# A change to a kernel

A Trainium2 kernel in raw Bass. Each change is traced through the code before it is run; then its result is given, and at the end why.

## The inputs

From the reference program:

~~~python
D_MODEL = 2048
BATCH = 1
SEQ = 256
DEPTH = 2
GRID_W = 64
CTX_LEN = 256
HD = 64
H_A = 8
D_A = H_A * HD
H_B = 12
HKV_B = 4
D_B = H_B * HD
KV_B = HKV_B * HD
H_C = 6
NOPE_C = 128
ROPE_DIM = 64
QK_C = NOPE_C + ROPE_DIM
V_C = 128
D_C = H_C * V_C
Q_LORA = 768
KV_LORA = 512
D_MIX = D_A + D_B + D_C
N_IN = 3 * D_A + D_B + 2 * KV_B + Q_LORA + KV_LORA + ROPE_DIM + D_MIX
NA_ROWS = 8
NA_COLS = 16
SW_WINDOW = 128
SW_BLOCK = 128
Q_BLOCK = 128
ROPE_BASE = 10000.0
ADA_SCALE = 0.5
EPS = 1e-6
NEG_INF = -1e30
DEPTH_2 = 1
N_META = 16
POOL_WIDTH = D_MODEL
POOL_WINDOWS = (2, 4, 8, 16)
N_POOL_GROUPS = len(POOL_WINDOWS)
POOL_GROUP = POOL_WIDTH // N_POOL_GROUPS
CONV_WIDTH = D_MODEL
CONV_K = 3
N_BRANCHES = 2
FFN_HIDDEN = ((8 * D_MODEL // 3 + 255) // 256) * 256
IN_PROJ_WIDTH = POOL_WIDTH + 3 * CONV_WIDTH + N_BRANCHES * D_MODEL
_drawn_inputs = setup_inputs
def setup_inputs(seed=0):
    out = dict(first_inputs(seed))
    for name, value in second_inputs(seed + 1).items():
        if name != "x":
            out[name + "_2"] = value
    return out
def setup_inputs(seed=0):
    import zlib
    import numpy as np
    out = dict(_drawn_inputs(seed))
    spreads = {}
    factors = {'norm_w': 8.0,
     'b_ada': 8.0,
     'qn_a': 8.0,
     'kn_a': 8.0,
     'rpb_a': 8.0,
     'qn_b': 8.0,
     'kn_b': 8.0,
     'sink_b': 8.0,
     'qa_norm': 8.0,
     'kva_norm': 8.0,
     'w_qb': 3.327,
     'qn_c': 8.0,
     'kn_c': 8.0,
     'norm_mix_g_2': 2.993,
     'b_gate_2': 8.0,
     'pool_scale_2': 47.021,
     'norm_ffn_g_2': 20.173,
     'norm_final_g_2': 7.772}
    for name, (base, spread) in spreads.items():
        noise = np.random.default_rng([zlib.crc32(name.encode()), seed]).standard_normal(out[name].shape)
        drawn = base * np.exp(spread * noise) if base else spread * noise
        out[name] = __import__('jax').numpy.asarray(drawn.astype(out[name].dtype))
    for name, factor in factors.items():
        out[name] = (out[name] * factor).astype(out[name].dtype)
    return out
~~~

## The kernel

This version passes the check below. Parts that the changes do not touch are left out, as marked.

~~~python
import concourse.bass as bass
import numpy as np
from concourse import mybir
F32 = mybir.dt.float32
F32R = mybir.dt.float32r
ALU = mybir.AluOpType
ACT = mybir.ActivationFunctionType
AXX = mybir.AxisListType.X
P = 128
D = 2048
DT = D // P
L = 256
DEPTH = 2
# ... lines 14 to 28 left out
CH = 1024
RAW = 4
RING = 3
LEAD = 2
# ... lines 33 to 35 left out
T_QN, T_KN, T_VC, T_QR, T_KVHI = 0, 6, 12, 18, 22
T_KR = (21, 26, 27)
T_AROW_C = 22
def table(fields):
    at, out = 0, {}
# ... lines 41 to 44 left out
CONST, NCONST = table([
    ("ident", P), ("band", 5 * P), ("cols", GRID_W), ("cos", 2 * HD), ("sin", 2 * HD), ("mean", 1), ("sum4", 2),
# ... lines 47 to 56 left out
    def up(self, *keys):
        self.n += self.step
        for k in keys:
            self.table[k if isinstance(k, tuple) else (k,)] = self.n
        return self.sem, self.step
    def at(self, *key):
        return self.sem, self.table[key] if Sig.known else 0
# ... lines 64 to 66 left out
    def then_inc(self, sem, step):
        return self
    def wait_ge(self, sem, n):
        return self
    def emit(self, *args, **kwargs):
        return self
    matmul = transpose = activation = tensor_tensor = tensor_scalar = scalar_tensor_tensor = emit
    tensor_copy = tensor_reduce = tensor_tensor_reduce = reciprocal = memset = dma_start = emit
class Group:
    def __init__(self, kind, layer, index, kt, width, cols, n, x, pieces, source, ready=None):
        self.kind, self.layer, self.index, self.kt, self.width, self.cols = kind, layer, index, kt, width, cols
# ... lines 78 to 84 stand in the diff
def layer_groups(l):
    qa, ka, va = 0, 512, 1024
    qb, kb, vb = 1536, 2304, 2560
    cq, ckv, kpe, z = 2816, 3584, 4096, 4160
    nq = L if l else 2 * L
# ... lines 90 to 96 left out
    for kind, cols, tt in (("ckv", cols_of(ckv, 512), tk), ("cq0", cols_of(cq, 512), tq),
                           ("cq1", cols_of(cq + 512, 256) + hb[8:], tq),
                           ("kvb", cols_of(kb, 256) + cols_of(vb, 256), tk), ("qb", hb[:8], tq),
                           ("ka", cols_of(ka, 512), tk), ("qa", cols_of(qa, 512), tq),
                           ("va", cols_of(va, 512), tk)):
        first.append(Group(kind, l, 0, DT, 512, cols, P * tt, "h", tt + 2, "w_in"))
    for i in range(3):
        c = [(h * QK_C + a, h * QK_C + a + HD) for h in (2 * i, 2 * i + 1) for a in range(0, QK_C, HD)]
        second.append(Group("wqb", l, i, 6, 384, c, nq, "cq", tq + 2, "w_qb", "cq" if i == 0 else None))
# ... lines 106 to 108 left out
    for i in range(4):
        third.append(Group("wout", l, i, DT, 512, [(512 * i, 512 * i + 512)], nq, "y", 4, "w_out",
# ... lines 111 to 138 left out
class Slot:
    def __init__(self, kind, layer, s, tile, stream, qt, streams):
        self.kind, self.layer, self.s, self.tile, self.stream, self.qt = kind, layer, s, tile, stream, qt
        self.nk = 256 if stream else 512
# ... lines 143 to 146 left out
def slots_of(kind, l):
    streams = 1 if l else 2
    out = []
    for t in range({"B": 6, "A": 4, "C": 3}[kind]):
# ... lines 151 to 154 left out
class Plan:
    def __init__(self):
        self.steps, self.splits, self.groups, self.loads = [], [], [], []
        self.pending, self.turn, self.owner = [], 0, {0: None, 4: None}
        self.queue, self.at = [], 0
# ... lines 160 to 169 left out
    def enqueue(self, groups):
        for g in groups:
            g.id, g.m0 = len(self.groups), len(self.queue)
            self.groups.append(g)
            self.queue += [(g, c) for c in range(g.nch)]
    def gemm(self, groups):
        for g in groups:
# ... lines 177 to 182 stand in the diff
            for c in range(g.nch):
                if g.ready in ("h", "hn_mix", "hn_ffn", "cq"):
                    upto = min(g.kt, 2 * c + 4)
                    for k in range(made, upto):
                        self.add("make", g, k)
                    made = upto
                if g.kind == "wqb" and (g.index == 1 or g.index == 2 and c == 0):
                    self.add("make_kv", g.layer, 3 * (g.index - 1) + c)
# ... lines 191 to 197 stand in the diff
            self.pending = [(g, p) for p in range(g.pieces)]
    def flush(self):
        for p in self.pending:
            self.add("evac", *p)
        self.pending = []
    def ada(self, g, c):
        self.add("ada", g, c, len(self.loads))
        self.loads.append(("ada", g, c))
def make_plan():
    pl = Plan()
    every = []
    layers = [layer_groups(l) for l in range(DEPTH)]
# ... lines 210 to 224 left out
    for _ in range(LEAD):
# ... lines 226 to 230 left out
    def ada_some(n, upto):
        ada_turn()
        for _ in range(n):
            if nada[0] < upto * 8 and not full:
# ... lines 235 to 239 left out
    for l, (first, second, third) in enumerate(layers):
        upto = 20 if l == 0 else 24
        pl.add("layer", l)
# ... lines 243 to 245 left out
        pl.turn, pl.owner = 0, {0: None, 4: None}
        per = 2 if l == 0 else 1
        for kind in "BA":
            slots = slots_of(kind, l)
            for s in range(len(slots) + 4):
                pl.add("att", kind, l, slots, s)
                ada_some(per, upto)
        ada_some(-nada[0] % 8, upto)
# ... lines 254 to 259 left out
        pl.turn, pl.owner = 0, {0: None, 4: None}
        slots = slots_of("C", l)
        left = upto * 8 - nada[0]
        per = -(-left // len(slots)) + 1
        for s in range(len(slots) + 4):
            pl.add("att", "C", l, slots, s)
            ada_some(per, upto)
        while nada[0] < upto * 8:
            ada_some(8, upto)
# ... lines 269 to 283 left out
def build(nc, d):
    pl = make_plan()
# ... lines 286 to 291 left out
    a_ev, v_ev, p_ev, e_ev = sig("a_ev"), sig("v_ev"), sig("p_ev"), sig("e_ev")
    scored, turned, valued = sig("scored"), sig("turned"), sig("valued")
    maxed, normed, v_copied, a_copied, exped = (sig(n) for n in ("maxed", "normed", "v_copied", "a_copied", "exped"))
# ... lines 295 to 301 left out
    by_engine = {"PE": (used, ada_used, e_ev, scored, turned, valued), "AC": (hi, a_ev, a_copied, exped, y_hi),
                 "VE": (lo, v_ev, maxed, normed, v_copied, y_made, y_lo), "PO": (p_ev,)}
    place = [(nc.sbuf_base + 63) // 64 * 64]
    def region(nbytes):
        at = place[0]
        place[0] += (nbytes + 31) // 32 * 32
        assert place[0] <= nc.sbuf_usable_end, (place[0], nc.sbuf_usable_end)
        return at
    def sb(name, shape, dt, at):
        return nc.alloc_sbuf_tensor_at("sb_" + name, list(shape), dt, offset=at)
    def own(name, shape, dt=F32):
        return sb(name, shape, dt, region(4 * int(np.prod(shape[1:]))))
# ... lines 314 to 319 left out
    nsink = own("nsink", [P, 2 * H_B])
    stat = own("stat", [P, 4, 2, 4])
    ssq = own("ssq", [P, 8, 8])
    rq = own("rq", [P, 4, 4])
    sk = own("sk", [P, 4])
# ... lines 325 to 330 stand in the diff
    HB = 16 * TB
    HH = sb("hi", [P, DT, 512], F32R, block)
    HL = sb("lo", [P, DT, 512], F32R, block + HB)
    HF = sb("hi_f", [P, DT, 512], F32, block)
    LF = sb("lo_f", [P, DT, 512], F32, block + HB)
    bias = [sb(f"bias{t}", [P, 9, 256], F32, block + t * HB + 10 * TB) for t in range(2)]
    t_at = block + 2 * HB
    T = sb("T", [P, 32, 512], F32, t_at)
    TR = sb("T_r", [P, 32, 512], F32R, t_at)
    VB = sb("vb", [P, 4, 256], F32, t_at + T_VB * TB)
    VA = sb("va", [P, 4, 512], F32, t_at + T_VA * TB)
    VC = sb("vc", [P, 4, 768], F32, t_at + T_VC * TB)
    KP = sb("kp", [P, 4, HD], F32, t_at + 32 * TB)
    s_at = t_at + 32 * TB + 1024
    SC = sb("scr", [P, 12, 512], F32, s_at)
    PB = sb("p", [P, 2, 2, 512], F32, s_at)
    PT0 = sb("pt", [P, 2, 4, 256], F32, s_at + 4 * TB)
    PTC = sb("ptc", [P, 2, 2, 256], F32, s_at + 8 * TB)
    ZB = sb("zb", [P, 2, 512], F32, s_at + 10 * TB)
    NB = DT * N2 * 4
    PH = sb("pooled_hi", [P, DT, N2], F32R, block)
    PL = sb("pooled_lo", [P, DT, N2], F32R, block + NB)
    CHI = sb("conv_hi", [P, DT, N2], F32R, block + 2 * NB)
    CLO = sb("conv_lo", [P, DT, N2], F32R, block + 3 * NB)
    YA = sb("ya", [P, DT, N2], F32, block + 4 * NB)
    G4 = sb("g4", [P, 4, N2], F32, block + 5 * NB)
    FH = sb("ffn_hi", [P, FT, N2], F32R, block)
    FL = sb("ffn_lo", [P, FT, N2], F32R, block + FT * N2 * 4)
    hn_at = block + 2 * FT * N2 * 4
    NH = sb("hn_hi", [P, DT, N2], F32R, hn_at)
    NL = sb("hn_lo", [P, DT, N2], F32R, hn_at + NB)
# ... lines 362 to 364 left out
    RES = sb("res", [P, DT, N2], F32, res_at)
    T2 = sb("tmp2", [P, 8, N2 + 16], F32, block + 3 * NB)
    T3 = sb("tmp3", [P, 4, N2], F32, t3_at)
    T4 = sb("tmp4", [P, 4, N2], F32, hn_at)
    CV = sb("cv", [P, 4, N2 + 2], F32, block + 5 * NB)
    PS = nc.alloc_psum_tensor("ps", [P, 8, 512], F32)
    def C(name, rows=P):
# ... lines 372 to 376 left out
    ident = C("ident")
# ... lines 378 to 381 left out
    def mask_of(t, h):
        if t.stream:
            return zero256
        if t.kind == "A":
            return two(bias[t.qt][:, 2 * t.tile + h, :], (8 - 2 * t.tile - h) * 256)
        if t.kind == "B":
            return two(const[:, band0:band0 + 256], 384) if t.qt else const[:, band0 + 128:band0 + 640]
        return two(zero256, 0)
    x_of = {"h": (HH, HL, 0), "y": (HH, HL, 0), "cq": (HH[:, 10:16, :], HL[:, 10:16, :], 0),
# ... lines 391 to 396 stand in the diff
        if t.layer and t.tile % 2:
            return (LF if h else HF)[:, 0:4, 256:512]
        return PT0[:, h, :, :]
    def arow_of(g):
        if g < ADA_FIRST:
            return SC[:, 11, :]
        return T[:, T_AROW_C, :] if adaphase[g] == "C" else HF[:, 15, :]
# ... lines 404 to 411 left out
    drains = {"z": "a", "kpe": "a", "ckv": "av", "cq0": "av", "cq1": "av", "kvb": "av", "qb": "av", "ka": "av",
              "qa": "av", "va": "av", "wqb": "av", "wkvb": "av", "wout": "v", "u": "a", "gc": "a", "ya": "v", "v": "v",
# ... lines 414 to 436 left out
    def sync_engine(SP):
        SP.dma_start(param[:, :], d["param"]).then_inc(*param_in.up("in"))
        for n, what in enumerate(pl.loads):
            s = n % RAW
            if n >= RAW:
# ... lines 442 to 444 left out
                else:
                    SP.wait_ge(*lo.at(was[0].id, was[1]))
            width = CH
            if what[0] != "ada":
                g, c = what
                width = min(g.kpc, g.kt - c * g.kpc) * g.width
# ... lines 451 to 454 left out
    def tensor_engine(PE):
        def ada_chunk(g, c, n):
# ... lines 457 to 461 left out
            for j in range(2):
                k = 2 * c + j
                t = 32 * (k % 4)
                mm = PE.matmul(PS[t:t + 32, ada_bank(g), :], cond[:, k, :], raw[:, n % RAW, 512 * j:512 * j + 512],
                               start=k < 4, stop=k >= 12, tile_position=(0, t))
            mm.then_inc(*ada_used.up((g, c)))
        def ada_turn(g):
            PE.wait_ge(*a_ev.at("arow", g))
            for m in range(4):
                mm = PE.matmul(PS[:, ada_bank(g), 2 * m:2 * m + 2], arow_of(g)[:, m * P:(m + 1) * P], C("sum4"),
                               start=True, stop=True)
            mm.then_inc(*e_ev.up(("ada", g)))
        def mean(tag, buf, first, last, *keys):
            n, bank = squares_of(tag)[2:4]
            for t, a, w in token_tiles(n):
                mm = PE.matmul(PS[0:w, bank, t:t + 1], buf[:, a:a + w], C("mean"), start=first and t == 0, stop=last,
                               skip_group_check=True)
            mm.then_inc(*e_ev.up(*keys))
        def rstd_rows(tag):
            n, bank = squares_of(tag)[2:4]
            PE.wait_ge(*v_ev.at("recip", tag))
            for t, a, w in token_tiles(n):
                mm = PE.matmul(PS[:, bank, a:a + w], ssq[0:w, 0, t:t + 1].to_broadcast([w, P]), ident[0:w, 0:w],
                               start=True, stop=True)
            mm.then_inc(*e_ev.up(("rows", tag)))
        def ready(g, k):
            if g.ready == "h":
                PE.wait_ge(*v_ev.at("h", g.layer, k))
            elif g.ready == "cq":
                PE.wait_ge(*v_ev.at("cq_lo", g.layer, k))
            elif g.ready == "ckv":
                PE.wait_ge(*v_ev.at("ckv_lo", g.layer, k))
            elif g.ready == "y" and k == 0:
                PE.wait_ge(*y_lo.at("C", g.layer, 2, 0 if g.layer else 1, 1))
            elif g.ready in ("hn_mix", "hn_ffn"):
                PE.wait_ge(*v_ev.at(g.ready, k))
            elif g.ready == "pooled":
                PE.wait_ge(*v_ev.at("pooled", 4 * g.index + k))
            elif g.ready in ("conv", "mixed"):
# ... lines 501 to 513 stand in the diff
                xh, xl, off = x_of[g.x]
# ... lines 515 to 520 stand in the diff
                    for t in range(g.n // P):
                        o = PS[:, g.base + t, 0:g.width]
                        xt = slice(P * t, P * t + P)
                        PE.matmul(o, xh[:, k, xt], wh, start=k == 0, stop=False)
                        PE.matmul(o, xh[:, k, xt], wl, start=False, stop=False)
                        mm = PE.matmul(o, xl[:, k, xt], wh, start=False, stop=k == g.kt - 1)
                else:
                    for t in range(g.width // P):
                        o = PS[:, g.base + t, 0:g.n]
# ... lines 530 to 533 left out
                        mm = PE.matmul(o, wlo[:, s, w], xh[:, k, cols], start=False, stop=k == g.kt - 1)
            mm.then_inc(*used.up((g.id, c), *([("done", g.id)] if c == g.nch - 1 else [])))
        def evac(g, p):
            l = g.layer
            if g.kind == "kpe":
                if p == 0:
                    PE.wait_ge(*a_ev.at("kpt", l))
                    for t in range(4):
                        mm = PE.transpose(PS[:, g.base, t * P:(t + 1) * P], SC[:, 7, t * P:(t + 1) * P], ident)
                    mm.then_inc(*e_ev.up(("kpt", l)))
            elif g.kind in X_KINDS and g.kind != "va":
# ... lines 545 to 549 left out
                key = (g.id, t)
                PE.wait_ge(*a_ev.at("read", *key))
                PE.wait_ge(*v_ev.at("made", *key))
                if g.kind == "wkvb":
                    PE.wait_ge(*p_ev.at("roped", *key))
                b = g.base + t
                if g.kind in ("wqb", "wkvb"):
                    step = QK_C if g.kind == "wqb" else P
                    for h in range(2):
                        PE.transpose(PS[:, b, h * P:h * P + P], q[:, step * h:step * h + P], ident)
                    mm = PE.transpose(PS[:, b, 2 * P:3 * P], r[:, 0:P], ident)
                else:
                    for i in range(2 if g.kind == "kvb" else 4):
                        mm = PE.transpose(PS[:, b, i * P:i * P + P], q[:, i * P:i * P + P], ident)
                mm.then_inc(*e_ev.up(("pb", *key)))
            elif g.kind in ("wout", "wo", "down"):
                tag = {"wout": l, "wo": "wo", "down": "down"}[g.kind]
                k = 4 * g.index + p
                acc, bufs, _, bank, npool = squares_of(tag)
                if k == npool:
                    PE.wait_ge(*p_ev.at("sq", tag, npool - 1))
                    PE.wait_ge(*v_ev.at("free", before_last(g).id))
# ... lines 572 to 575 left out
        def before_last(g):
            return pl.groups[g.id - 1]
        def att(kind, l, slots, s):
            if s < len(slots):
                t = slots[s]
                if s >= 2:
                    PE.wait_ge(*maxed.at(kind, l, s - 2, 1))
                q, k = {"A": (T_QA + t.tile, T_KA + t.tile), "B": (T_QB + t.tile, T_KB + t.tile // 3),
                        "C": (None, None)}[kind]
                for h in range(2):
                    o = PS[:, 2 * (s % 2) + h, 0:t.nk]
                    half = slice(64 * h, 64 * h + 64)
                    qs, ks = slice(t.q0, t.q0 + P), slice(t.k0, t.k0 + t.nk)
                    if kind == "C":
                        head = 2 * t.tile + h
                        PE.matmul(o, T[:, T_QN + head, qs], T[:, T_KN + head, ks], start=True, stop=True,
                                  skip_group_check=True)
                        mm = PE.matmul(o, T[half, T_QR + t.tile, qs], T[half, T_KR[t.tile], ks], start=False, stop=True,
                                       tile_position=(64 * h, 0), skip_group_check=True)
                    else:
# ... lines 596 to 611 stand in the diff
                PE.wait_ge(*a_copied.at(kind, l, s - 3))
                bank = O_BANK
                if t.stream == 0 or kind == "C":
                    prior = o_prior(t)
                    if prior is not None:
                        PE.wait_ge(*y_made.at(kind, l, *prior))
                kts = (2, 3) if t.stream else (0, 1, 2, 3)
                if kind == "C":
                    for h in range(2):
                        a = P * (2 * t.tile + h)
                        for i, kt in enumerate(kts):
                            mm = PE.matmul(PS[:, bank, 256 * h:256 * h + 256], VC[:, kt, a:a + P], pt_of(t, h)[:, i, :],
                                           start=i == 0, stop=i == len(kts) - 1)
                else:
                    v, a = (VA, P * t.tile) if kind == "A" else (VB, P * (t.tile // 3))
                    for i, kt in enumerate(kts):
                        for h in range(2):
                            o = PS[64 * h:64 * h + 64, bank, 256 * t.stream:256 * t.stream + 256]
                            mm = PE.matmul(o, v[:, kt, a + 64 * h:a + 64 * h + 64], pt_of(t, h)[:, i, :], start=i == 0,
                                           stop=i == len(kts) - 1)
                mm.then_inc(*valued.up((kind, l, t.tile, t.stream)))
        for st in pl.steps:
# ... lines 634 to 643 left out
            elif st[0] == "mean":
                PE.wait_ge(*p_ev.at("sq", "x", DT - 1))
                PE.wait_ge(*const_in.at("in"))
                mean("x", squares_of("x")[0], True, True, ("msq", "x", DT - 1))
            elif st[0] == "layer":
# ... lines 649 to 663 left out
    def o_prior(t):
        if t.stream:
            return (t.tile, 0)
        return (t.tile - 1, 0 if t.layer else 1) if t.tile else None
# ... lines 668 to 679 left out
    def scalar_engine(AC):
        def split(m):
            g, c, n = pl.splits[m]
            s, r = m % RING, n % RAW
            width = min(g.kpc, g.kt - c * g.kpc) * g.width
            AC.wait_ge(*raw_in[r].at(n))
            if m >= RING:
                was = pl.splits[m - RING]
                AC.wait_ge(*used.at(was[0].id, was[1]))
            AC.activation(whi[:, s, 0:width], raw[:, r, 0:width], ACT.Copy).then_inc(*hi.up((g.id, c)))
# ... lines 690 to 694 left out
        def square(tag, k):
# ... lines 696 to 700 left out
            if k >= 3:
                if k - 2 < npool:
                    AC.wait_ge(*p_ev.at("sq", tag, k - 2))
# ... lines 704 to 715 left out
        def make_h(l, k):
# ... lines 717 to 725 left out
            if k == 0 and l:
                AC.wait_ge(*used.at("done", layer_last[l - 1].id))
# ... lines 728 to 732 left out
        def evac(g, p):
            l, gid = g.layer, g.id
            if p == 0:
                AC.wait_ge(*used.at("done", gid))
            if g.kind == "z":
# ... lines 738 to 740 left out
                AC.activation(SC[:, 8 + p, 0:g.n], PS[:, g.base + p, 0:g.n], ACT.Silu).then_inc(
# ... lines 742 to 744 left out
            elif g.kind == "va":
                if p < 4:
                    AC.activation(VA[:, p, :], PS[:, g.base + p, :], ACT.Copy).then_inc(
# ... lines 748 to 757 left out
            elif g.kind == "u":
# ... lines 759 to 763 left out
                AC.activation(T2[:, 4 * (p % 2), 16:16 + N2], PS[:, g.base + p, 0:N2], ACT.Copy).then_inc(
# ... lines 765 to 767 left out
            elif g.kind == "gc":
# ... lines 769 to 772 left out
                ins.then_inc(*a_ev.up(("gc", g.index), ("free", gid)))
# ... lines 774 to 784 left out
            elif g.kind == "gbr":
# ... lines 786 to 790 left out
                ins.then_inc(*a_ev.up(("gbr", g.index), ("free", gid)))
# ... lines 792 to 795 left out
            elif g.kind == "ffn":
# ... lines 797 to 801 left out
                AC.activation(T3[:, 2 + p, 0:L], PS[:, g.base + p, 0:L], ACT.Silu).then_inc(
# ... lines 803 to 805 left out
        def kpe(g, p):
            l = g.layer
            if p == 0:
                AC.activation(SC[:, 7, :], PS[:, g.base, :], ACT.Copy).then_inc(*a_ev.up(("kpt", l)))
                AC.wait_ge(*e_ev.at("kpt", l))
            t = p
            AC.activation(SC[:, 5, t * HD:(t + 1) * HD], PS[:, g.base, t * P:t * P + HD], ACT.Copy).then_inc(
                *a_ev.up(("kp", l, t)))
            AC.activation(SC[:, 5, 256 + t * HD:256 + (t + 1) * HD], PS[:, g.base, t * P:t * P + HD], ACT.Square,
                          accum_out=sk[:, t:t + 1]).then_inc(
                *a_ev.up(("sk", l, t), *([("free", g.id)] if t == 3 else [])))
        squared = {}
        def heads(g, p):
            l, nt = g.layer, g.n // P
            if p < nt:
                t = p
                key = (g.id, t)
                sq = SC[:, t % 2, :]
                src = PS[:, g.base + t, :]
# ... lines 825 to 837 left out
                elif g.kind == "wqb":
# ... lines 839 to 849 left out
                if g.kind not in ("ckv", "cq0"):
                    n = heads_at[g.kind][1] if g.kind in heads_at else 2
                    d_ = HD if g.kind in heads_at else QK_C
                    j = 1 + (g.id * 4 + t) % 6
                    AC.wait_ge(*v_ev.at("ss", *key))
                    AC.activation(ssq[:, j, 0:n], ssq[:, j, 0:n], ACT.Sqrt, bias=C("eps"), scale=1.0 / d_).then_inc(
                        *a_ev.up(("root", *key)))
            t = p - 2
            if t >= 0:
                key = (g.id, t)
                b = PS[:, g.base + t, :]
                tok = slice(P * t, P * t + P)
                lat = t < 2
                free = [("free", g.id)] if t == nt - 1 else []
                AC.wait_ge(*e_ev.at("pb", *key))
                def out(tile, n, src, scale):
                    o = T[:, tile:tile + n, tok]
                    i = b[:, src * P:(src + n) * P].rearrange("p (a b) -> p a b", b=P)
                    if scale is None:
# ... lines 869 to 885 left out
                elif g.kind == "wqb":
# ... lines 887 to 889 left out
                ins.then_inc(*a_ev.up(("pa", *key), *free))
        def latent_roots(l):
            AC.wait_ge(*v_ev.at("rq_sum", l))
            AC.activation(rq[:, :, 0], rq[:, :, 0], ACT.Sqrt, bias=C("eps"), scale=1.0 / Q_LORA)
            AC.activation(rq[:, :, 2], rq[:, :, 2], ACT.Sqrt, bias=C("eps"), scale=1.0 / KV_LORA).then_inc(
# ... lines 895 to 900 left out
            if k == 0:
                AC.wait_ge(*v_ev.at("cq_lo", l, 5))
            AC.activation(TR[:, T_KVHI + k, :], T[:, T_CKV + k, :], ACT.Copy,
                          scale=Pm("kva_norm", 4 * l + k)).then_inc(*a_ev.up(("ckv", l, k)))
        def att(kind, l, slots, s):
# ... lines 906 to 912 stand in the diff
                    if kind == "B":
                        i = H_B * l + 2 * t.tile + h
                        ins = AC.activation(st_[:, 3:4], Pm("sink", i), ACT.Exp, bias=st_[:, 0:1])
                    ins.then_inc(*exped.up((kind, l, s, h)))
            if s >= 2 and s - 2 < len(slots):
                t = slots[s - 2]
                AC.wait_ge(*turned.at(kind, l, s - 2, 1))
                prior = pt_prior(t)
                if prior is not None:
                    AC.wait_ge(*valued.at(kind, l, prior, t.stream))
                AC.activation(pt_of(t, 1)[:, :, P * t.qt:P * t.qt + P],
                              PS[:, 5, 0:t.nk].rearrange("p (a b) -> p a b", b=P), ACT.Copy).then_inc(
                    *a_copied.up((kind, l, s - 2)))
            for t, h in finishing(kind, slots, s):
# ... lines 927 to 929 left out
        for st in pl.steps:
            if st[0] == "start":
                AC.wait_ge(*param_in.at("in"))
                AC.wait_ge(*p_ev.at("cond0"))
# ... lines 934 to 944 left out
            elif st[0] == "layer":
# ... lines 946 to 952 left out
            elif st[0] == "make":
                g, k = st[1:]
                if g.ready == "h":
                    make_h(g.layer, k)
                elif g.ready == "cq":
                    make_cq(g.layer, k)
# ... lines 959 to 962 left out
            elif st[0] == "sqrt_table":
                AC.activation(ssq[:, 7, 0:1], C("eps"), ACT.Sqrt)
# ... lines 965 to 973 left out
    def pt_prior(t):
        back = 2 if t.layer and t.stream == 0 else 1
        return t.tile - back if t.tile >= back else None
    def finishing(kind, slots, s):
        if s >= 4 and s - 4 < len(slots):
            t = slots[s - 4]
            if kind == "C":
# ... lines 981 to 983 left out
    def y_of(t, h):
        nq = L if t.layer else 2 * L
        if t.kind == "C":
            return 10 + 2 * t.tile + h, slice(256 * t.stream, 256 * t.stream + 256), h
        return (t.tile if t.kind == "A" else 4 + t.tile), slice(0, nq), t.tile % 2
    def vector_engine(VE):
        def mine(ins, *keys):
            return ins.then_inc(*v_ev.up(*keys))
        def split(m):
            g, c, n = pl.splits[m]
            s, r = m % RING, n % RAW
            width = min(g.kpc, g.kt - c * g.kpc) * g.width
            VE.wait_ge(*hi.at(g.id, c))
            VE.tensor_tensor(wlo[:, s, 0:width], raw[:, r, 0:width], whi[:, s, 0:width].bitcast(F32),
                             ALU.subtract).then_inc(*lo.up((g.id, c)))
# ... lines 999 to 1056 left out
        def evac(g, p):
            l, gid = g.layer, g.id
            if p == 0:
                VE.wait_ge(*used.at("done", gid))
            if g.kind in X_KINDS and g.kind != "va":
                heads(g, p)
            elif g.kind == "wout":
# ... lines 1064 to 1071 left out
                ins.then_inc(*v_ev.up(("x", l, k), *([("free", gid)] if p == 3 else [])))
            elif g.kind in ("wo", "down"):
                k = 4 * g.index + p
                VE.tensor_tensor(RES[:, k, META:], RES[:, k, META:], PS[:, g.base + p, 0:L], ALU.add).then_inc(
                    *v_ev.up(("x", g.kind, k), *([("free", gid)] if p == 3 else [])))
            elif g.kind == "u":
                k, w_ = 4 * g.index + p, WINDOWS[g.index]
                base = 4 * (p % 2)
# ... lines 1080 to 1092 left out
                VE.scalar_tensor_tensor(T2[:, base + 3, 0:L], T2[:, src, 16 + META:16 + N2], 1.0 / w_,
                                        T2[:, base, 16 + META:16 + N2], ALU.mult, ALU.subtract).then_inc(
                    *v_ev.up(("pool_sum", k)))
                VE.wait_ge(*a_ev.at("pooled", k))
                VE.tensor_tensor(PL[:, k, 0:L], T2[:, base + 3, 0:L], PH[:, k, 0:L].bitcast(F32), ALU.subtract).then_inc(
                    *v_ev.up(("pooled", k)))
            elif g.kind == "ya":
# ... lines 1100 to 1102 left out
                ins.then_inc(*v_ev.up(("ya", g.index), ("free", gid)))
            elif g.kind == "v":
# ... lines 1105 to 1107 left out
                ins.then_inc(*v_ev.up(("cv", g.index), ("free", gid)))
            elif g.kind == "gb":
# ... lines 1110 to 1120 left out
                VE.tensor_tensor(Y, Y, PS[:, g.base + p, 0:L], ALU.mult).then_inc(
# ... lines 1122 to 1130 left out
            elif g.kind == "mix":
# ... lines 1132 to 1137 left out
                VE.tensor_tensor(Y, PS[:, g.base + p, 0:L], G4[:, p, 0:L], ALU.mult).then_inc(
# ... lines 1139 to 1144 left out
            elif g.kind == "ffn":
# ... lines 1146 to 1150 left out
                VE.tensor_tensor(Y, T3[:, 2 + p, 0:L], PS[:, g.base + 2 + p, 0:L], ALU.mult).then_inc(
# ... lines 1152 to 1154 left out
        def heads(g, p):
            l, nt = g.layer, g.n // P
            if p < nt:
# ... lines 1158 to 1163 left out
                if t >= 3:
                    VE.wait_ge(*e_ev.at("pb", g.id, t - 3))
                if t >= 2 and g.kind == "wqb":
                    VE.wait_ge(*e_ev.at("pb", g.id, t - 2))
# ... lines 1168 to 1170 left out
                elif g.kind in heads_at:
# ... lines 1172 to 1184 left out
                    if g.kind in rope_kind and lat:
                        VE.wait_ge(*p_ev.at("swapped", *key))
# ... lines 1187 to 1191 left out
                else:
                    VE.wait_ge(*a_ev.at("sqh", *key))
                    if g.kind == "wqb":
# ... lines 1195 to 1210 left out
                        if lat:
                            VE.tensor_tensor(q3, s3, f.to_broadcast([P, 2, QK_C]), ALU.mult).then_inc(
                                *v_ev.up(("normed", *key)))
                            VE.wait_ge(*p_ev.at("swapped", *key))
# ... lines 1215 to 1242 left out
            if t >= 0:
                key = (g.id, t)
                free = [("free", g.id)] if t == nt - 1 else []
                if g.kind in ("wqb", "wkvb"):
                    VE.wait_ge(*a_ev.at("pa", *key))
                    tile = T_QR + g.index if g.kind == "wqb" else T_KR[g.index]
                    w_ = wq[:, 4 * l + 3:4 * l + 4] if g.kind == "wqb" else Pm("kn_r", l)
                    o, i = T[:, tile, P * t:P * t + P], PS[:, g.base + t, 2 * P:3 * P]
                    ins = VE.tensor_copy(o, i) if t < 2 else VE.tensor_scalar(o, i, w_, None, ALU.mult)
                    ins.then_inc(*v_ev.up(("pv", *key), *free))
                elif free:
                    v_ev.table["free", g.id] = v_ev.n
# ... lines 1255 to 1271 left out
            VE.scalar_tensor_tensor(TR[:, T_CKV + k, :], T[:, T_CKV + k, :], Pm("kva_norm", 4 * l + k),
                                    TR[:, T_KVHI + k, :].bitcast(F32), ALU.mult, ALU.subtract).then_inc(
                *v_ev.up(("ckv_lo", l, k)))
        def att(kind, l, slots, s):
            if s < len(slots):
# ... lines 1277 to 1289 stand in the diff
                t = slots[s - 1]
                for h in range(2):
                    st_ = stat[:, (s - 1) % 4, h, :]
                    VE.wait_ge(*exped.at(kind, l, s - 1, h))
                    if kind == "B":
                        VE.tensor_tensor(st_[:, 1:2], st_[:, 1:2], st_[:, 3:4], ALU.add).then_inc(*v_ev.up())
# ... lines 1296 to 1302 stand in the diff
                VE.wait_ge(*turned.at(kind, l, s - 2, 0))
                prior = pt_prior(t)
                if prior is not None:
                    VE.wait_ge(*valued.at(kind, l, prior, t.stream))
                VE.tensor_copy(pt_of(t, 0)[:, :, P * t.qt:P * t.qt + P],
                               PS[:, 4, 0:t.nk].rearrange("p (a b) -> p a b", b=P)).then_inc(
                    *v_copied.up((kind, l, s - 2)))
            done = finishing(kind, slots, s)
            for t, h in done:
                y, n, zb = y_of(t, h)
                VE.wait_ge(*valued.at(kind, l, t.tile, t.stream))
                if t.stream == 0 or kind != "C":
                    VE.wait_ge(*z_in[zb].at(l, y))
                src = PS[:, O_BANK, 256 * h:256 * h + 256] if kind == "C" else PS[:, O_BANK, n]
                ins = VE.tensor_tensor(ZB[:, zb, n], src, ZB[:, zb, n], ALU.mult)
            if done:
                ins.then_inc(*y_made.up((kind, l, t.tile, t.stream)))
            for t, h in done:
# ... lines 1321 to 1324 left out
        for st in pl.steps:
            if st[0] == "start":
                VE.wait_ge(*param_in.at("in"))
                for l in range(DEPTH):
# ... lines 1329 to 1339 left out
            elif st[0] == "layer":
# ... lines 1341 to 1345 left out
            elif st[0] == "make":
                g, k = st[1:]
                if g.ready == "h":
                    make_h(g.layer, k)
                elif g.ready == "cq":
                    make_cq(g.layer, k)
# ... lines 1352 to 1370 left out
    layer_last = [None] * DEPTH
    for g in pl.groups:
        if g.kind == "wout" and g.index == 3:
            layer_last[g.layer] = g
    def pool_engine(PO):
        def square(tag, k):
            acc, bufs, n, _, npool = squares_of(tag)
            if 1 <= k < npool:
                PO.wait_ge(*a_ev.at("sq", tag, k))
                if k > 1:
                    PO.wait_ge(*p_ev.last())
                PO.tensor_tensor(acc[:, 0:n], acc[:, 0:n], bufs[k % 2][:, 0:n], ALU.add).then_inc(*p_ev.up(("sq", tag, k)))
        def load_rope(l):
            PO.dma_start(rope[:, :, :, :].rearrange("p a b c -> p (a b c)"), d["rope"][l]).then_inc(*rope_in.up(l))
        def make_rope(l):
            PO.wait_ge(*rope_in.at(l))
            for j, name in enumerate(("cos", "sin")):
                v = rope[:, :, j, :]
                PO.tensor_tensor(v, v, C(name).unsqueeze(1).to_broadcast([P, 4, 2 * HD]), ALU.mult).then_inc(*p_ev.up())
            PO.wait_ge(*p_ev.last())
            for kind, scale in ((0, HD ** -0.5), (2, QK_C ** -0.5)):
                v = rope[:, kind, :, :]
                PO.tensor_scalar(v, v, float(scale), None, ALU.mult).then_inc(*p_ev.up(("rope", l)))
            PO.wait_ge(*p_ev.last())
        def swap(dst, src, n, kind, t, *keys):
            w_ = rope[:, kind, 1, t * HD:(t + 1) * HD].rearrange("p (b c) -> p b c", c=32)
            PO.wait_ge(*p_ev.last())
# ... lines 1398 to 1402 left out
            ins.then_inc(*p_ev.up(*keys))
        def heads(g, p):
# ... lines 1405 to 1410 left out
            if g.kind in rope_kind and t < 2:
                a, n = heads_at[g.kind]
                PO.wait_ge(*v_ev.at("normed", *key))
                swap(r[:, 0:n * HD].rearrange("p (h c) -> p h c", c=HD),
                     q[:, a:a + n * HD].rearrange("p (h c) -> p h c", c=HD), n, rope_kind[g.kind], t, ("swapped", *key))
            elif g.kind == "wqb" and t < 2:
                PO.wait_ge(*v_ev.at("normed", *key))
                swap(r[:, 0:P].rearrange("p (h c) -> p h c", c=HD),
                     q[:, 0:384].rearrange("p (h c) -> p h c", c=QK_C)[:, :, P:QK_C], 2, 2, t, ("swapped", *key))
            elif g.kind == "wkvb":
                j = 1 + (g.id * 4 + t) % 6
                PO.wait_ge(*v_ev.at("rs", *key))
                if t >= 2:
                    PO.wait_ge(*e_ev.at("pb", g.id, t - 2))
# ... lines 1425 to 1428 left out
        def kpe(g, t):
# ... lines 1430 to 1432 left out
            if t >= 2:
                PO.tensor_copy(KP[:, t, :], src).then_inc(*p_ev.up(("kp", l, t), *([("free", g.id)] if t == 3 else [])))
# ... lines 1435 to 1437 left out
            PO.tensor_tensor(KP[:, t, :], src, rope[:, 3, 0, t * HD:(t + 1) * HD], ALU.mult).then_inc(*p_ev.up())
            PO.wait_ge(*p_ev.last())
            PO.tensor_tensor(KP[:, t, :], KP[:, t, :], r, ALU.add).then_inc(*p_ev.up(("kp", l, t)))
# ... lines 1441 to 1445 left out
        def load_bias(l, t):
            PO.dma_start(bias[t][:, 0:8, :].rearrange("p a b -> p (a b)"), d["bias"][l, t]).then_inc(*bias_in[t].up(l))
            PO.memset(bias[t][:, 8, :], 0.0).then_inc(*p_ev.up())
        def mask_bias(l, t):
            PO.wait_ge(*bias_in[t].at(l))
            v = bias[t][:, 0:8, :].rearrange("p a (b c) -> p (a b) c", c=GRID_W)
            PO.tensor_tensor(v, v, C("cols").unsqueeze(1).to_broadcast([P, 4 * H_A, GRID_W]), ALU.add).then_inc(
                *p_ev.up(("bias", l, t)))
        prior = {0: None, 1: None}
        for st in pl.steps:
            if st[0] == "start":
                PO.memset(cond[:, :, :], 0.0).then_inc(*p_ev.up(("cond0",)))
# ... lines 1458 to 1464 left out
            elif st[0] == "evac":
                g, p = st[1:]
                if g.kind == "z":
                    i = 4 * g.index + p
                    PO.wait_ge(*a_ev.at("z", g.layer, i))
                    PO.dma_start(d["z"][i][:, 0:g.n], SC[:, 8 + p, 0:g.n]).then_inc(*z_out[p].up((g.layer, g.index)))
# ... lines 1471 to 1496 left out
            elif st[0] == "att":
                kind, l, slots, s = st[1:]
# ... lines 1499 to 1501 left out
                    if kind == "C" and not t.ends_tile:
# ... lines 1503 to 1562 left out
def pack(inputs):
# ... lines 1564 to 1568 left out
    for n, what in enumerate(loads):
        if what[0] == "ada":
            g, c = what[1:]
            w = f["w_ada"][g // 12]
            k0, nk, cols, width = 2 * c, 2, [(g % 12 * 512, g % 12 * 512 + 512)], 512
        else:
# ... lines 1575 to 1580 left out
            k0, nk, cols, width = c * g.kpc, min(g.kpc, g.kt - c * g.kpc), g.cols, g.width
        blk = w[k0 * P:(k0 + nk) * P].reshape(nk, P, -1)
        dst = stream[n, :, :nk * width].reshape(P, nk, width)
        at = 0
# ... lines 1585 to 1647 left out
~~~

## The check

Each version is built for the chip and then run in the instruction-level simulator with its race detector on. The run must end, and the outputs must be finite and agree with the reference within bounds. A version can fail by a data race, a semaphore race, a deadlock, NaN or inf, wrong values, a read of memory that it has not written, or a refusal by the build. The simulator fills memory that was never written with NaN and refuses most reads of bytes that still belong to an earlier tile.

## Change 1, to the kernel above

~~~diff
--- before.py
+++ after.py
@@ -78,7 +78,7 @@
         self.n, self.x, self.pieces, self.source, self.ready = n, x, pieces, source, ready
         self.kpc = CH // width
         self.nch = -(-kt // self.kpc)
-        self.base = self.before = self.id = None
+        self.base = self.before = self.after = self.id = None
 X_KINDS = ("ckv", "cq0", "cq1", "kvb", "qb", "ka", "qa", "va", "wqb", "wkvb")
 def cols_of(a, n, step=HD):
     return [(c, c + step) for c in range(a, a + n, step)]
@@ -177,6 +177,8 @@
             g.base = 4 * self.turn
             self.turn ^= 1
             g.before, self.owner[g.base] = self.owner[g.base], g
+        for g, after in zip(groups, groups[1:] + [None]):
+            g.after, g.starts = after, g is groups[0]
             done = 0
             waiting, self.pending = self.pending, []
             made = 0
@@ -191,7 +193,7 @@
                 while len(self.splits) < g.m0 + c + 1 + LEAD and self.at < len(self.queue):
                     self.split()
                 self.add("chunk", g, c)
-                upto = len(waiting) if c == g.nch - 1 else (c + 1) * len(waiting) // g.nch
+                upto = -(-(c + 1) * len(waiting) // g.nch)
                 for p in waiting[done:upto]:
                     self.add("evac", *p)
                 done = upto
@@ -325,6 +327,7 @@
     rope = own("rope", [P, 4, 2, 2 * HD])
     raw = own("raw", [P, RAW, CH])
     whi = own("whi", [P, RING, CH], F32R)
+    whi_f = sb("whi_f", [P, RING, CH], F32, place[0] - 4 * RING * CH)
     wlo = own("wlo", [P, RING, CH], F32R)
     TB = 2048
     block = region(16 * TB * 2 + 32 * TB + 1024 + 12 * TB)
@@ -391,6 +394,15 @@
             "ckv": (TR[:, T_KVHI:T_KVHI + 4, :], TR[:, T_CKV:T_CKV + 4, :], 0),
             "hn": (NH, NL, 0), "latent": (NH, NL, META), "conv": (CHI, CLO, 0),
             "mixed": (PH, PL, 0), "ffn": (FH, FL, 0)}
+    def p_of(t, h):
+        if t.s % 3 < 2:
+            return PB[:, t.s % 3, h, 0:t.nk]
+        return whi_f[:, idle_slot[t.kind, t.layer], 512 * h:512 * h + t.nk]
+    idle_slot = {}
+    for l in range(DEPTH):
+        for kinds, first_kind in (("BA", "wqb"), ("C", "wout")):
+            for kind in kinds:
+                idle_slot[kind, l] = next((g.m0 + LEAD) % RING for g in pl.groups if g.kind == first_kind and g.layer == l)
     def pt_of(t, h):
         if t.stream:
             return PTC[:, h, :, :]
@@ -501,13 +513,16 @@
                 PE.wait_ge(*v_ev.at(g.ready, k))
             elif g.ready == "ffn":
                 PE.wait_ge(*v_ev.at("ffn", k))
+        def banks_free(g):
+            if g.before is not None:
+                for e in drains[g.before.kind]:
+                    PE.wait_ge(*{"a": a_ev, "v": v_ev, "p": p_ev}[e].at("free", g.before.id))
         def chunk(g, c):
             m = g.m0 + c
             s = m % RING
             PE.wait_ge(*lo.at(g.id, c))
-            if c == 0 and g.before is not None:
-                for e in drains[g.before.kind]:
-                    PE.wait_ge(*{"a": a_ev, "v": v_ev, "p": p_ev}[e].at("free", g.before.id))
+            if c == 0 and g.starts:
+                banks_free(g)
             if g.x == "pooled":
                 xh, xl, off = PH[:, 4 * g.index:4 * g.index + 4, :], PL[:, 4 * g.index:4 * g.index + 4, :], 0
             else:
@@ -515,6 +530,8 @@
             ks = range(c * g.kpc, min(g.kt, (c + 1) * g.kpc))
             for j, k in enumerate(ks):
                 ready(g, k)
+                if k == g.kt - 1 and g.after is not None:
+                    banks_free(g.after)
                 w0 = j * g.width
                 if g.kind in X_KINDS:
                     wh, wl = whi[:, s, w0:w0 + g.width], wlo[:, s, w0:w0 + g.width]
@@ -596,16 +613,15 @@
                         mm = PE.matmul(o, T[half, q, qs], T[half, k, ks], start=True, stop=True,
                                        tile_position=(64 * h, 0))
                     mm.then_inc(*scored.up((kind, l, s, h)))
-            if 1 <= s <= len(slots):
-                t = slots[s - 1]
+            if 2 <= s < len(slots) + 2:
+                t = slots[s - 2]
                 for h in range(2):
-                    PE.wait_ge(*normed.at(kind, l, s - 1, h))
-                    if s >= 2:
-                        PE.wait_ge(*(a_copied if h else v_copied).at(kind, l, s - 2))
+                    PE.wait_ge(*normed.at(kind, l, s - 2, h))
+                    if s >= 3:
+                        PE.wait_ge(*(a_copied if h else v_copied).at(kind, l, s - 3))
                     for kt in range(t.nk // P):
-                        mm = PE.transpose(PS[:, 4 + h, kt * P:kt * P + P], PB[:, (s - 1) % 2, h, kt * P:kt * P + P],
-                                          ident)
-                    mm.then_inc(*turned.up((kind, l, s - 1, h)))
+                        mm = PE.transpose(PS[:, 4 + h, kt * P:kt * P + P], p_of(t, h)[:, kt * P:kt * P + P], ident)
+                    mm.then_inc(*turned.up((kind, l, s - 2, h)))
             if s >= 3 and s - 3 < len(slots) and slots[s - 3].ends_stream:
                 t = slots[s - 3]
                 PE.wait_ge(*v_copied.at(kind, l, s - 3))
@@ -906,7 +922,7 @@
             if s < len(slots):
                 t = slots[s]
                 for h in range(2):
-                    p_ = PB[:, s % 2, h, 0:t.nk]
+                    p_ = p_of(t, h)
                     st_ = stat[:, s % 4, h, :]
                     AC.wait_ge(*maxed.at(kind, l, s, h))
                     ins = AC.activation(p_, p_, ACT.Exp, bias=st_[:, 0:1], scale=-1.0, accum_out=st_[:, 1:2])
@@ -1277,13 +1293,13 @@
                 t = slots[s]
                 for h in range(2):
                     VE.wait_ge(*scored.at(kind, l, s, h))
-                    if s >= 2:
-                        VE.wait_ge(*turned.at(kind, l, s - 2, h))
+                    if s >= 3:
+                        VE.wait_ge(*turned.at(kind, l, s - 3, h))
                     if kind == "A" and s < 2 and h == 0:
                         VE.wait_ge(*p_ev.at("bias", l, s))
                     i = H_B * l + 2 * t.tile + h
                     first = nsink[:, i:i + 1] if kind == "B" else BIG
-                    VE.tensor_tensor_reduce(PB[:, s % 2, h, 0:t.nk], PS[:, 2 * (s % 2) + h, 0:t.nk], mask_of(t, h), -1.0,
+                    VE.tensor_tensor_reduce(p_of(t, h), PS[:, 2 * (s % 2) + h, 0:t.nk], mask_of(t, h), -1.0,
                                             first, ALU.add, ALU.min, stat[:, s % 4, h, 0:1]).then_inc(
                         *maxed.up((kind, l, s, h)))
             if 1 <= s <= len(slots):
@@ -1296,7 +1312,7 @@
                         VE.wait_ge(*v_ev.last())
                     VE.reciprocal(st_[:, 2:3], st_[:, 1:2]).then_inc(*v_ev.up())
                     VE.wait_ge(*v_ev.last())
-                    p_ = PB[:, (s - 1) % 2, h, 0:t.nk]
+                    p_ = p_of(t, h)
                     VE.tensor_scalar(p_, p_, st_[:, 2:3], None, ALU.mult).then_inc(*normed.up((kind, l, s - 1, h)))
             if s >= 2 and s - 2 < len(slots):
                 t = slots[s - 2]
~~~

### Trace

1. Hunks in order.
 - `Group` gains `after`.
 - `gemm` sets `base`/`before` for all groups first, then `after` and `starts`.
 - The evac schedule becomes `upto = -(-(c + 1) * len(waiting) // g.nch)`.
 - `whi_f` is an F32 view over `whi` (3 slots of 1024).
 - `p_of` and `idle_slot` make three probability buffers: PB 0, PB 1 and one `whi` slot.
 - `banks_free` is waited for at the first group's c == 0, and otherwise before the last k of the preceding group.
 - PE transposes move from step s+1 to s+2 (banks 4, 5; `normed`, `v_copied`, `a_copied`, `turned`).
 - AC exp, VE reduce and VE scaling use `p_of`; VE waits `turned` at s-3.

2. `whi_f` address. `whi` takes 4*3*1024 = 12288 bytes, a multiple of 32, so `region` adds no padding and `place[0] - 12288` is exactly its start. Each half needs 512*h + nk <= 1024, which fits one slot. No new space is used.

3. Is the borrowed slot idle? On entry to B attention, the split loop has run up to LEAD = 2 chunks past the last one, so m0 and m0+1 of wqb 0 hold two slots at most. `idle_slot` is (m0+2) % 3, which is chunk m0-1's slot. Its last reader on PE is the previous gemm. VE writes it first at s = 2, after `scored(.., 2, h)`, which PE issues later; matmuls complete in program order, as the Trainium skill's TensorE page states. VE's own subtract from that slot precedes chunk m0-1 through `lo`. The slot is clear to write.

4. Reclaiming that slot: split m0+2 writes `whi` from AC. AC has already waited `turned.at(kind, l, s - 2, 1)` for every slot in the attention loop, and h = 0 precedes h = 1 on PE. So all transposes from the slot are finished. The read-before-overwrite question is settled by that wait.

5. Attention rotation, first trips. At s = 2 PE scores slot 2 after `maxed(0, 1)`, then transposes slot 0 after `normed(0, h)`. VE at s = 2 writes buffer 2 and normalises slot 1, then waits `turned(0, 0)`. At s = 3 VE waits `turned(0, h)`, then rewrites buffer 0; PE waits the copies of slot 0, then transposes slot 1 into banks 4 and 5. At s = 5 the reduce reuses buffer 2 after `turned(2, h)`, issued by PE at s = 4. For the last slot n-1, the transpose comes at s = n+1, within `2 <= s < len(slots) + 2`, and its copy at s = n+1 on AC and VE. Value matmuls for s-3 find their copies already requested. `stat[:, s % 4]` is used only up to s+1. No cycle appears here.

6. From B to A: A's slots 0 to 2 carry no `turned` wait. VE waited `turned(.., 0)` for B's last slot; the h = 1 transpose precedes A's scores on PE, and VE waits those scores. That covers both halves.

7. The new gemm wait. The chunk of g at k == kt-1 now calls `banks_free(g.after)`. With two bank sets alternating inside a call, `g.after.before` is the group just before g. So PE, before g's last k, waits until that group's pieces have been evacuated. Are those pieces, including PE's own part, issued before g's last chunk? The plan adds `("chunk", g, c)` first and the evac steps after it. Everything is issued before the last chunk only when ceil((nch-1)*len/nch) = len, which needs len(waiting) < nch.

8. First-layer input groups from `ckv` to `va`: kt = 16, width 512, kpc = 2, nch = 8, pieces 6. At c = 6, upto = ceil(42/8) = 6. All six pieces precede chunk 7. These groups are served by the new rounding.

9. Groups wqb: kt = 6, width 384, kpc = 1024 // 384 = 2, nch = 3, pieces tq + 2 = 6 at layer 0. For wqb 1, waiting is wqb 0's six pieces: upto 2, 4, 6. Pieces 4 and 5 follow chunk 2. Chunk 2 holds k = 5 = kt-1 and waits `free` of wqb 0 on both a_ev and v_ev (`drains["wqb"]` is "av"). On AC, `free` goes with t = nt-1 = 3 after `AC.wait_ge(*e_ev.at("pb", *key))`. PE's `pb` for t = 3 comes in some evac piece; the line giving PE's t from p is left out. If t = p-1, it falls in piece 4, behind the blocked chunk. If t = p, it is in piece 3 and passes. This instance hangs on a hidden line.

10. Groups wkvb do not leave that doubt. Their constructor is left out, but `ready` waits `ckv_lo` per k and `x_of["ckv"]` spans four tiles, so kt = KV_LORA/128 = 4. Three index values for six heads mean two heads each, 2*(128+128) = 512 columns; hence kpc = 2, nch = 2. The `make_kv` steps inside wqb 1 and wqb 2 prepare their input, which places wkvb after wqb, in what appears to be the same list `second`.

11. Run wkvb 0 at layer 0: waiting holds wqb 2's six pieces. c = 0: upto = ceil(6/2) = 3, so pieces 0, 1, 2 are issued. c = 1: the chunk, holding k = 2 and 3, comes next. At k = 3, `banks_free(wkvb 1)` waits `free` of wqb 2. That `free` needs AC's and VE's t = 3 parts. AC waits `e_ev` `pb` for t = 3, and VE's copy waits AC's `pa` for t = 3. PE's `pb` for t = 3 waits `v_ev` `made` for t = 3, which VE produces in piece 3 (`if p < nt: t = p`). Whether PE pairs t with p, p-1 or p-2, its transpose lies in piece 3, 4 or 5, all behind chunk 1 in PE's in-order program.

12. The cycle is therefore: PE waits for `free`(wqb 2); AC waits for `pb`(wqb 2, 3); PE issues `pb` only after the chunk it is stuck in. No other engine increments `pb`. The same shape repeats at wkvb 1 and 2.

13. Could the old code have had this? The old wait stood at c == 0 of the next group, after all waiting pieces had been issued. Moving it one k earlier is what puts it ahead of its own producer.

14. Could `after` be None there? Only if that group ended its `gemm` call; those call lines are left out. The parameter is a list with pipelining of `pending` between its groups, and layers are unpacked as `first, second, third`, so `second` going in as one list is the strong reading.

15. Other gemms briefly: the wout, wo and ffn kinds have kt >= 16 with 4 pieces against 8 or more chunks at width 512, so their pieces precede the last chunk.

16. Weighing: the probability rotation and borrowed slot close on `scored`, `turned` and PE's completion order. The moved bank wait makes PE wait on work queued behind it on every schedule, at layer 0's second gemm, no later than wkvb 0. The forecast is a deadlock, met before any value could be compared.

Verdict before the run: it deadlocks (chance of passing: 5 in 100).

### Result

The version deadlocked.

~~~text
DeadlockException: Deadlock detected!
simulate(): machine quiescent with 12 timeline(s) still parked — deadlock:
  Core 0: ACT waits for PE, PE waits for ACT.
  Core 0: ACT is stuck at I-26392 (Activation, kernel.py:886): e_ev (Sem111) is 53 and must be >= 54. PE I-6246 (Matmult, kernel.py:577) would add 1, but comes 16 instructions after I-6229, where PE is stuck; 88 more instructions would add to it.
  Core 0: PE is stuck at I-6229 (EventSemaphore, just before kernel.py:541): a_ev (Sem108) is 199 and must be >= 201. ACT I-26392 (Activation, kernel.py:886) would add 1, but ACT is stuck at it; 550 more instructions would add to it.
  Core 0: SP is stuck at I-635 (DMACopy, kernel.py:463): lo (Sem105) is 106 and must be >= 107. DVE I-31704 (TensorTensor, kernel.py:1013) would add 1, but comes 3 instructions after I-31698, where DVE is stuck; 711 more instructions would add
~~~

## Trying a fix

Steps 7, 11 and 12 found this. PE I-6229 needs 201 on a_ev, at 199. ACT needs 54 on e_ev, at 53, and the adding transpose I-6246 stands 16 instructions behind PE's wait. The remaining pieces must precede the last chunk; this keeps the early wait. The cut SP line only follows.

~~~diff
--- before.py
+++ after.py
@@ -193,4 +193,8 @@
                 while len(self.splits) < g.m0 + c + 1 + LEAD and self.at < len(self.queue):
                     self.split()
+                if c == g.nch - 1 and g.after is not None:
+                    for p in waiting[done:]:
+                        self.add("evac", *p)
+                    done = len(waiting)
                 self.add("chunk", g, c)
                 upto = -(-(c + 1) * len(waiting) // g.nch)
~~~

Every piece behind `banks_free(g.after)` now precedes the waiting chunk, whatever `nch` is. The pieces keep their order among themselves and stay behind the splits and makes of that chunk, so mainly PE's order changes; its transposes use the other bank set. No space is added. The remaining risk is a fault that the deadlock hid, in the borrowed `whi` slot or in a left-out evacuation line. Chance of passing: 82 in 100.

The patched version passed the check.

The run confirms that queuing the remaining pieces before the last chunk cures the cycle; the patched version was not run on a chip. It gives up PE's overlap of that chunk with those pieces. "Steps 7, 11 and 12 found this" rests on left-out lines: a_ev two short fits step 9's wqb 1. "must precede the last chunk" is too strong: waiting at the next group's c == 0 would also break this cycle.

## Why change 1 failed

The rule comes from the code: an engine may wait only for work whose own producers on that engine stand earlier in its stream. Before the change the bank wait stood at c == 0 of the next group, after all waiting pieces were queued.

The instance is likely wqb 1's last chunk waiting for wqb 0, not wkvb 0 waiting for wqb 2. AC does `pa` with `t = p - 2`, and `free` comes with pa(3). Two increments short therefore fits AC held at pa(2). For wqb 1, pieces 4 and 5 follow the last chunk, so PE would pair t with p-2. If PE used p-1, wqb 1 would already hang with only pa(3) missing. If it used p, wkvb 0 would leave only pb(3), again one short.

A chip would hang too: the code makes PE wait for work that only later instructions in its own stream can release. The message confirms it.

The trace in hindsight. The verdict of a deadlock was right. Steps 7 and 9 decided it, with `upto` 2, 4, 6 and the last chunk ahead of pieces 4 and 5. Step 9 weighed only t = p-1 and t = p. The message's two missing increments fit t = p-2, which puts pb(2) in piece 4 and pb(3) in piece 5, so the doubt likely closes towards a hang there.

Step 12's "AC waits for `pb`(wqb 2, 3)" is false for its own case on that reading: with pieces 0 to 2 issued, VE's piece 3 would wait for pb(1), and AC's piece 3 would wait first for `ss` of t = 3, which VE has yet to produce. The failing run stopped before that later wkvb instance. Its "The same shape repeats at wkvb 1 and 2" is likely false for wkvb 2: if that group ends its `gemm` call, as step 14's reading has it, its `after` is None and its last chunk has no `banks_free` wait.

Steps 10, 11 and 14 rested on left-out constructors and gemm calls. Step 15 guessed left-out shapes: for ffn, `T3[:, 2 + p, 0:L]` in a `T3` of four tiles allows two pieces, not four, which leaves its conclusion as it was. Steps 2 to 6, on the probability buffers, agree with the patched version, which keeps them and passed.

To carry over. When a wait is moved earlier in an engine's stream, check for each shape (here pieces against chunks) that every instruction of that same engine on which the awaited work depends, through other engines too, stands before the wait.
